# A change to a kernel

A Trainium2 kernel in Tile. Each change is traced through the code before it is run; then its result is given, and at the end why.

## The inputs

From the reference program:

~~~python
D_MODEL = 1024
BATCH = 1
SEQ = 512
DEPTH = 2
CHUNK = 128
N_MIXERS = 2
N_SGU_LAYERS = (DEPTH + 1) // 2
N_RET_LAYERS = DEPTH // 2
EPS = 1e-6
SGU_WIDTH = D_MODEL
SGU_GROUPS = 8
SGU_GROUP_DIM = SGU_WIDTH // SGU_GROUPS
RET_HEADS = 4
RET_QK_DIM = D_MODEL // RET_HEADS
RET_V_DIM = 2 * D_MODEL // RET_HEADS
RET_QK_WIDTH = RET_HEADS * RET_QK_DIM
RET_V_WIDTH = RET_HEADS * RET_V_DIM
RET_IN_WIDTH = 2 * RET_QK_WIDTH + 2 * RET_V_WIDTH
ROPE_BASE = 10000.0
FFN_HIDDEN = -(-8 * D_MODEL // (3 * 256)) * 256
kernel_name = "hybrid_sgu_retention_trunk"
_drawn_inputs = setup_inputs
def setup_inputs(seed: int = 0) -> dict:
    key = jax.random.key(seed)
    ks = jax.random.split(key, 16)
    f32 = jnp.float32
    def nrm(k, shape, scale):
        return jax.random.normal(k, shape, f32) * scale
    na, nb = N_SGU_LAYERS, N_RET_LAYERS
    x = jax.random.normal(ks[0], (BATCH, SEQ, D_MODEL), f32)
    positions = jnp.broadcast_to(jnp.arange(SEQ, dtype=jnp.int32), (BATCH, SEQ))
    return {
        "x": x,
        "positions": positions,
        "mix_norm_g": 1.0 + nrm(ks[1], (DEPTH, D_MODEL), 0.02),
        "ffn_norm_g": 1.0 + nrm(ks[2], (DEPTH, D_MODEL), 0.02),
        "final_norm_g": 1.0 + nrm(ks[3], (D_MODEL,), 0.02),
        "sgu_w_in": nrm(ks[4], (na, D_MODEL, 2 * SGU_WIDTH), D_MODEL ** -0.5),
        "sgu_w_s": nrm(ks[5], (na, SGU_GROUPS, CHUNK, CHUNK), CHUNK ** -0.5),
        "sgu_b_s": 1.0 + nrm(ks[6], (na, SGU_GROUPS, CHUNK), 0.02),
        "sgu_ln_g": 1.0 + nrm(ks[7], (na, SGU_WIDTH), 0.02),
        "sgu_ln_b": nrm(ks[8], (na, SGU_WIDTH), 0.02),
        "sgu_w_out": nrm(ks[9], (na, SGU_WIDTH, D_MODEL), SGU_WIDTH ** -0.5),
        "ret_w_in": nrm(ks[10], (nb, D_MODEL, RET_IN_WIDTH), D_MODEL ** -0.5),
        "ret_gn_g": 1.0 + nrm(ks[11], (nb, RET_V_WIDTH), 0.02),
        "ret_w_out": nrm(ks[12], (nb, RET_V_WIDTH, D_MODEL), RET_V_WIDTH ** -0.5),
        "ffn_w_gu": nrm(ks[13], (DEPTH, D_MODEL, 2 * FFN_HIDDEN), D_MODEL ** -0.5),
        "ffn_w_down": nrm(ks[14], (DEPTH, FFN_HIDDEN, D_MODEL), FFN_HIDDEN ** -0.5),
    }
def setup_inputs(seed=0):
    import zlib
    import numpy as np
    out = dict(_drawn_inputs(seed))
    spreads = {}
    factors = {'ffn_norm_g': 2.939,
     'final_norm_g': 3.003,
     'sgu_b_s': 3.881,
     'sgu_ln_g': 5.808,
     'sgu_ln_b': 6.458,
     'ret_gn_g': 7.015}
    for name, (base, spread) in spreads.items():
        noise = np.random.default_rng([zlib.crc32(name.encode()), seed]).standard_normal(out[name].shape)
        drawn = base * np.exp(spread * noise) if base else spread * noise
        out[name] = __import__('jax').numpy.asarray(drawn.astype(out[name].dtype))
    for name, factor in factors.items():
        out[name] = (out[name] * factor).astype(out[name].dtype)
    return out
~~~

## The kernel

This version passes the check below. Parts that the changes do not touch are left out, as marked.

~~~python
from contextlib import ExitStack
import concourse.bass as bass
import concourse.tile as tile
from concourse import mybir
from concourse.masks import make_identity
from concourse._compat import with_exitstack
F32 = mybir.dt.float32
F32R = mybir.dt.float32r
I32 = mybir.dt.int32
AF = mybir.ActivationFunctionType
ALU = mybir.AluOpType
PSUM = bass.MemoryType.PSUM
P = 128
T = 512
D = 1024
NC = T // P
KD = D // P
FF = 2816
KF = FF // P
HEADS = 4
GROUPS = 8
WAKE = 5
PREP = 5
FETCH = 8
ADD = 8
STEP = 3
LOAD = 3
HIGH = 6
SUM = 7
N_GEN = 38
N_TMP = 5
L6 = 0
L4 = 0
EPS = 1e-6
INV2PI = 0.15915494309189535
TWOPI = 6.283185307179586
def inv2pi_parts():
    parts, rest, bit = [], INV2PI_EXACT, 14
    for _ in range(5):
        whole = rest >> (EXACT_BITS - bit)
        parts.append(float(whole) * 2.0 ** -bit)
        rest -= whole << (EXACT_BITS - bit)
        bit += 12
    return parts
EXACT_BITS = 96
INV2PI_EXACT = 0x28BE60DB9391054A7F09D5F4
class Job:
    def __init__(self, run, steps=(), work=True):
        self.run, self.steps, self.work = run, list(steps), work
class Chain:
    going = []
    def __init__(self, *steps):
        self.steps = list(steps)
        self.step()
        Chain.going.append(self)
    def step(self):
        if self.steps:
            self.steps.pop(0)()
    def finish(self):
        while self.steps:
            self.step()
    @staticmethod
    def all_step():
        going, Chain.going = Chain.going, []
        for c in going:
            c.step()
        Chain.going = [c for c in going + Chain.going if c.steps]
def pipeline(jobs):
    weighted = [j for j in jobs if j.steps]
    leads = sorted({n for j in weighted for n, _ in j.steps})
    at = dict.fromkeys(leads, 0)
    done = 0
    for job in jobs:
        for n in leads if done else leads[::-1]:
            while at[n] < min(len(weighted), done + n):
                for m, step in weighted[at[n]].steps:
                    if m == n:
                        step()
                at[n] += 1
        if job.steps:
            done += 1
        if job.work:
            Chain.all_step()
        job.run()
@with_exitstack
def trunk(ctx, tc, x, positions, mix_g, ffn_g, fin_g, sgu_w_in, sgu_w_s, sgu_b_s, sgu_ln_g, sgu_ln_b,
          sgu_w_out, ret_w_in, ret_gn_g, ret_w_out, ffn_w_gu, ffn_w_down, invf, decay, out):
    nc = tc.nc
    const = ctx.enter_context(tc.tile_pool(name="const", bufs=1))
    xpool = ctx.enter_context(tc.tile_pool(name="xpool", bufs=1))
    gen = ctx.enter_context(tc.tile_pool(name="gen", bufs=N_GEN))
    xp = ctx.enter_context(tc.tile_pool(name="xp", bufs=2))
    tmp = ctx.enter_context(tc.tile_pool(name="tmp", bufs=N_TMP))
    small = ctx.enter_context(tc.tile_pool(name="small", bufs=2))
    psp = ctx.enter_context(tc.tile_pool(name="psp", bufs=1, space=PSUM))
    W2 = 2 * T
    H = T // 2
    def G(name, dtype=F32, shape=(P, 2, T)):
        return gen.tile(list(shape), dtype, tag="g", name=name)
    def XT(name, shape=(P, KD, T)):
        return xp.tile(list(shape), F32R, tag="x", name=name)
    def TMP(name):
        return tmp.tile([P, T], F32, tag="t", name=name)
    ps_free = [0, 1, 2, 3]
    ps_held = []
    def PS(name, shape=(P, 2, T)):
        s = ps_free.pop(0)
        t = psp.tile(list(shape), F32, tag=f"ps{s}", name=name)
        ps_held.append((t, s))
        return t
    def done(*tiles):
        for t in tiles:
            i = next(i for i, (u, _) in enumerate(ps_held) if u is t)
            ps_free.append(ps_held.pop(i)[1])
    def f32(t):
        return t.bitcast(F32)
    jobs = []
    def then(fn, work=False):
        jobs.append(Job(fn, work=work))
    late = []
    def late_one():
        if late:
            late.pop(0)()
    ident = const.tile([P, P], F32, name="ident")
    make_identity(nc, ident)
    ones = const.tile([P, P], F32, name="ones")
    nc.gpsimd.memset(ones, 1.0)
    eps = const.tile([P, 1], F32, name="eps")
    nc.gpsimd.memset(eps, EPS)
    onesr = const.tile([P, P], F32R, name="onesr")
    nc.vector.tensor_copy(onesr, ones)
    nc.scalar.activation(const.tile([P, 1], F32, name="first"), ones[:, 0:1], AF.Gelu_apprx_tanh)
    wake = PS("wake")
    for _ in range(WAKE):
        nc.tensor.matmul(wake[:, 0, 0:P], ones, ones, start=True, stop=True)
    done(wake)
    rows_in = {}
    def load_rows(queue, name, *srcs):
        n = sum(w.shape[0] * w.shape[1] for w in srcs) // P
        rows_in[name] = const.tile([n, P], F32, name=f"{name}_rows")
        r = 0
        for w in srcs:
            k = w.shape[0] * w.shape[1] // P
            queue.dma_start(rows_in[name][r:r + k], w.rearrange("l (m p) -> (l m) p", p=P))
            r += k
    def rows_to_cols(name):
        n = rows_in[name].shape[0]
        ps = PS(f"{name}_ps")
        nc.tensor.transpose(ps[:, 0, 0:n], rows_in[name], ident[0:n, 0:n])
        cols = const.tile([P, n], F32, name=f"{name}_cols")
        nc.vector.tensor_copy(cols, ps[:, 0, 0:n])
        done(ps)
        return lambda m: cols[:, m:m + 1]
    def fetch_tile(name, w, k0, nk, slices):
        wr = G(f"wr_{name}")
        c = 0
        for c0, n in slices:
            src = w[k0 * P:(k0 + nk) * P, c0:c0 + n].rearrange("(a p) n -> p a n", p=P)
            nc.sync.dma_start(wr[:, 0:nk, c:c + n], src)
            c += n
        return wr
    def halves(src, name, nk=2, cols=None):
        wh, wl = G(f"wh_{name}", F32R), G(f"wl_{name}", F32R)
        h, l, s = wh[:, 0:nk, :], wl[:, 0:nk, :], src[:, 0:nk, :]
        def high():
            if cols is None:
                nc.scalar.activation(h, s, AF.Copy)
            else:
                for a in range(nk):
                    nc.scalar.activation(h[:, a, :], s[:, a, :], AF.Copy, scale=cols[a])
        def low():
            if cols is None:
                nc.vector.tensor_tensor(l, s, f32(h), ALU.subtract)
            else:
                for a in range(nk):
                    nc.vector.scalar_tensor_tensor(l[:, a, :], s[:, a, :], cols[a], f32(h[:, a, :]), ALU.mult, ALU.subtract)
        return (wh, wl), high, low
    class Weights:
        def __init__(self, name, w, k0, slices, col_of=None):
            self.name, self.w, self.k0, self.slices = name, w, k0, slices
            self.cols = None if col_of is None else [col_of(k0 + a) for a in range(2)]
        def fetch(self):
            self.raw = fetch_tile(self.name, self.w, self.k0, 2, self.slices)
        def high(self):
            (self.h, self.l), high, self.low = halves(self.raw, self.name, 2, self.cols)
            high()
        def job(self, run):
            return Job(run, [(FETCH, self.fetch), (HIGH, self.high), (PREP, lambda: self.low())])
    def three(o, ah, al, bh, bl, start, stop):
        nc.tensor.matmul(o, ah, bh, start=start, stop=False, skip_group_check=True)
        nc.tensor.matmul(o, ah, bl, start=False, stop=False, skip_group_check=True)
        nc.tensor.matmul(o, al, bh, start=False, stop=stop, skip_group_check=True)
    xn = {}
    X = xpool.tile([P, NC, D], F32, name="X")
    def project_t(name, w, slices, evac, col_of=None, halves=False, mid=None):
        ws = [Weights(f"{name}_{kp}", w, 2 * kp, slices, col_of) for kp in range(KD // 2)]
        ps = []
        def run(kp, t0, t1):
            if not ps:
                ps.extend(PS(f"ps_{name}_{i}") for i in range(2))
            for m in range(4):
                o = ps[m // 2][:, m % 2, t0:t1]
                for a in range(2):
                    k = 2 * kp + a
                    sl = slice(m * P, (m + 1) * P)
                    first = k == 0 and (t1 == T)
                    three(o, ws[kp].h[:, a, sl], ws[kp].l[:, a, sl], xn["h"][:, k, t0:t1], xn["l"][:, k, t0:t1],
                          first, k == KD - 1)
        for kp in range(KD // 2):
            if halves:
                jobs.append(ws[kp].job(lambda kp=kp: run(kp, H, T)))
                if kp in (0, 2):
                    then(late_one)
            else:
                jobs.append(ws[kp].job(lambda kp=kp: run(kp, 0, T)))
            if mid and kp in mid:
                then(mid[kp])
        rest = []
        if halves:
            for kp in range(KD // 2):
                rest.append(Job(lambda kp=kp: run(kp, 0, H)))
                if mid and ("h", kp) in mid:
                    rest.append(Job(mid["h", kp], work=False))
        rest.append(Job(lambda: (evac(ps), done(*ps)), work=False))
        if not halves:
            jobs.extend(rest)
        return rest
    def project_n(name, w, slices, evac, col_of=None):
        ws = [Weights(f"{name}_{kp}", w, 2 * kp, slices, col_of) for kp in range(KD // 2)]
        ps = []
        def run(kp):
            if not ps:
                ps.extend(PS(f"ps_{name}_{i}") for i in range(2))
            for c in range(NC):
                natural_step(ps[c // 2][:, c % 2, :], c, kp, (ws[kp].h, ws[kp].l))
        for kp in range(KD // 2):
            jobs.append(ws[kp].job(lambda kp=kp: run(kp)))
        then(lambda: (evac(ps), done(*ps)))
    def natural_step(o, c, kp, w):
        wh, wl = w
        for a in range(2):
            k = 2 * kp + a
            sl = slice(c * P, (c + 1) * P)
            three(o, xn["h"][:, k, sl], xn["l"][:, k, sl], wh[:, a, :], wl[:, a, :], k == 0, k == KD - 1)
    ORDER = ("P1", "P7", "P6", "Q4", "P5", "P2", "P3")
    LATER = ("P1", "P7", "P6", "P2", "P5", "Q4", "P3")
    BLOCKS = {"P1": ("11",), "P7": ("22", "12"), "P6": ("22", "12", "11"), "Q4": ("22", "12", "11", "21"),
              "P5": ("12", "11"), "P2": ("21",), "P3": ("22",)}
    FROM = {"P6": "P7", "Q4": "P6"}
    def seven(name, w, groups, c1, c2, A, evac, mid=None, look=3, turned=False, order=ORDER, dma=(), onto=(),
              between=()):
        later = {"P6": L6, "Q4": L4} if "P6" in onto else {}
        steps = [(g, s, min(2, len(up) - s)) for g, (up, low) in enumerate(groups) for s in range(0, len(up), 2)]
        chain = {"P1": "X", "P7": "Y", "P6": "X", "Q4": "Y", "P5": "X", "P2": "Z", "P3": "X"}
        asks = [(p, g) for p in order for g in range(len(groups))]
        raw = {}
        parts = {}
        acc = {}
        def source(b, g, s, nk):
            k0 = groups[g][int(b[0]) - 1][s]
            c0 = (c1, c2)[int(b[1]) - 1]
            return w[k0 * P:(k0 + nk) * P, c0:c0 + T].rearrange("(a p) n -> p a n", p=P)
        def load(p, b, g, s, nk):
            raw[p, b, g, s] = G(f"wr_{name}_{p}{b}_{g}_{s}")
            nc.sync.dma_start(raw[p, b, g, s][:, 0:nk, :], source(b, g, s, nk))
        def add(p, b, g, s, nk):
            nc.gpsimd.dma_start(raw[p, 0, g, s][:, 0:nk, :], source(b, g, s, nk), accum_op=ALU.add)
        def fetch(p, g, s, nk):
            bs = BLOCKS[p]
            def first():
                load(p, bs[0], g, s, nk)
                raw[p, 0, g, s] = raw[p, bs[0], g, s]
            def second(b):
                return lambda: load(p, b, g, s, nk)
            if p in dma:
                n = len(bs) - 1
                return [(ADD + STEP * (n - 1) + LOAD, first)] + [
                    (ADD + STEP * (n - 1 - i), lambda b=b: add(p, b, g, s, nk)) for i, b in enumerate(bs[1:])]
            if p in FROM:
                return [(FETCH, second("21"))] if p == "Q4" and p not in onto else []
            if p == "P5":
                return [(FETCH, first)]
            return [(FETCH, first)] + [(FETCH, second(b)) for b in bs[1:]]
        def prepare(p, g, s, nk):
            lows = {}
            def plus(a, b):
                a, b = raw[a][:, 0:nk, :], raw[b][:, 0:nk, :]
                nc.vector.tensor_tensor(a, a, b, ALU.add)
            def total():
                if p in FROM:
                    raw[p, 0, g, s] = raw[FROM[p], 0, g, s]
                if p == "P7":
                    plus((p, 0, g, s), (p, "12", g, s))
                elif p == "P5":
                    plus((p, 0, g, s), ("P1", "11", g, s))
                elif p == "P6" and p not in onto:
                    plus((p, 0, g, s), ("P1", "11", g, s))
                elif p == "Q4" and p not in onto:
                    plus((p, 0, g, s), (p, "21", g, s))
            def high():
                parts[p, g, s], high_, lows[0] = halves(raw[p, 0, g, s], f"{name}_{p}_{g}_{s}", nk)
                high_()
            def low():
                lows[0]()
                for q in onto:
                    if FROM[q] == p:
                        add(p, BLOCKS[q][-1], g, s, nk)
            return ([] if p in dma else [(SUM, total)]) + [(HIGH, high), (PREP, low)]
        opens = ("P1", "P7", "P2")
        closes = ("Q4", "P2", "P3")
        chain = {"P1": "X", "P7": "Y", "P6": "X", "Q4": "Y", "P5": "X", "P2": "Z", "P3": "X"}
        def matmuls(p, g, s, nk, c):
            o = acc[chain[p]]
            ah, al = A(p, g)
            wh, wl = parts[p, g, s]
            cs = slice(c * P, (c + 1) * P)
            first = p in opens and (g, s) == steps[0][0:2]
            last = p in closes and (g, s, nk) == steps[-1]
            if not turned:
                for a in range(nk):
                    three(o[:, c, :], ah[:, s + a, cs], al[:, s + a, cs], wh[:, a, :], wl[:, a, :],
                          first and a == 0, last and a == nk - 1)
                return
            for m in (2 * c, 2 * c + 1):
                ms = slice(m * P, (m + 1) * P)
                for a in range(nk):
                    three(o[:, m, :], wh[:, a, ms], wl[:, a, ms], ah[:, s + a, :], al[:, s + a, :],
                          first and a == 0 and m == 2 * c, last and a == nk - 1)
        def run(i):
            p, (g, s, nk) = order[i // len(steps)], steps[i % len(steps)]
            if p in opens and i % len(steps) == 0:
                acc[chain[p]] = PS(f"{chain[p]}_{name}", (P, 4, H) if turned else (P, 2, T))
            if s == 0:
                j = asks.index((p, g))
                for q in asks[j:j + look]:
                    A(*q, ask=True)
            n = i % len(steps)
            if p != order[-1]:
                for c in range(2):
                    matmuls(p, g, s, nk, c)
                if n == len(steps) - 1:
                    evac(p, acc, None)
                    if p in closes:
                        done(acc[chain[p]])
            elif n < len(steps) - 2:
                for c in range(2):
                    matmuls(p, g, s, nk, c)
            elif n == len(steps) - 1:
                for c in range(2):
                    for st_ in steps[-2:]:
                        matmuls(p, *st_, c)
                    evac(p, acc, c)
                done(acc["X"])
            if mid and (p, n) in mid:
                mid[p, n]()
        for i in range(len(order) * len(steps)):
            p, st_ = order[i // len(steps)], steps[i % len(steps)]
            jobs.append(Job(lambda i=i: run(i), [(n - later.get(p, 0), step) for n, step in fetch(p, *st_) + prepare(p, *st_)]))
            if p == order[0] and i % len(steps) == len(steps) - 1:
                jobs.extend(between)
    def rows(k0, n):
        return [(list(range(k0, k0 + n // 2)), list(range(k0 + n // 2, k0 + n)))]
    def combos(name, quarter, sizes):
        made = {}
        sums = {}
        def new(n, g, dtype=F32):
            return G(f"{name}_{n}_{g}", dtype, (P, 4, H))[:, 0:sizes[g], :]
        def summed(n, g, a, b, op, dst=None):
            sums[n, g] = new(n, g) if dst is None else sums[dst, g]
            nc.vector.tensor_tensor(sums[n, g], a, b, op)
        def A(p, g, ask=False):
            if (p, g) not in made:
                sign = -1.0 if p in ("P5", "P3") else 1.0
                h, l = new(f"{p}h", g, F32R), new(f"{p}l", g, F32R)
                def src():
                    if p in ("P1", "Q4", "P2"):
                        return quarter(g, *{"P1": (0, 0), "Q4": (1, 1), "P2": (0, 1)}[p])
                    return sums[{"P7": "S3", "P6": "S2", "P5": "S1", "P3": "S2"}[p], g]
                def total():
                    if p == "P7":
                        summed("S3", g, quarter(g, 0, 0), quarter(g, 1, 0), ALU.subtract)
                    elif p == "P6":
                        summed("S1", g, quarter(g, 1, 0), quarter(g, 1, 1), ALU.subtract)
                        summed("S2", g, sums["S1", g], quarter(g, 0, 0), ALU.subtract)
                    elif p == "P3":
                        summed("S4", g, sums["S2", g], quarter(g, 0, 1), ALU.add, "S2")
                def high():
                    nc.scalar.activation(h, src(), AF.Copy, scale=sign)
                def low():
                    if sign == 1.0:
                        nc.vector.tensor_tensor(l, src(), f32(h), ALU.subtract)
                    else:
                        nc.vector.scalar_tensor_tensor(l, src(), sign, f32(h), ALU.mult, ALU.subtract)
                made[p, g] = Chain(*([total] if p in ("P7", "P6", "P3") else []), high, low), (h, l)
            chain, hl = made[p, g]
            if not ask:
                chain.finish()
            return hl
        return A
    def into_x(name, w, groups, A, ready=None, mid=None, look=3, halves=(0, 1)):
        norm = chunk_norm(name, ready) if ready else None
        def plus(i, j, ps, op, cs=(0, 1)):
            c0 = 2 * halves[i]
            q = X[:, c0 + cs[0]:c0 + cs[-1] + 1, j * T:(j + 1) * T]
            nc.vector.tensor_tensor(q, q, ps[:, cs[0]:cs[-1] + 1, :], op)
        def evac(p, acc, c):
            if p == "P1":
                t, q = G(f"s1_{name}"), X[:, 2 * halves[0]:2 * halves[0] + 2, 0:T]
                Chain(lambda: nc.scalar.activation(t, acc["X"], AF.Copy), lambda: nc.vector.tensor_tensor(q, q, t, ALU.add))
            elif p == "P7":
                plus(1, 1, acc["Y"], ALU.subtract)
            elif p == "P6":
                plus(1, 0, acc["X"], ALU.add)
            elif p == "Q4":
                plus(1, 0, acc["Y"], ALU.add)
                if norm:
                    norm(3, 0)
                    norm(2, 0)
            elif p == "P5" and norm:
                for k in (1, 0):
                    plus(1, 1, acc["X"], ALU.subtract, (k,))
                    norm(2 + k, 1)
            elif p == "P5":
                plus(1, 1, acc["X"], ALU.subtract)
            elif p == "P2":
                plus(0, 0, acc["Z"], ALU.add)
                if norm:
                    norm(0, 0)
                    norm(1, 0)
            elif norm:
                plus(0, 1, acc["X"], ALU.subtract, (c,))
                norm(c, 1)
            elif c == 1:
                plus(0, 1, acc["X"], ALU.subtract)
        mid = dict(mid or {})
        n = sum((len(up) + 1) // 2 for up, low in groups)
        if norm:
            for at in (("P2", n - 2), ("P2", n - 1)):
                mid[at] = late_one
        if n > 2:
            seven(name, w, groups, 0, T, A, evac, mid, look, dma=("P7",), onto=("P6", "Q4"))
        else:
            seven(name, w, groups, 0, T, A, evac, mid, look, order=LATER, dma=("P7", "P5"), onto=("Q4",))
    def last_rows(name, w, raws, ready, mid=None):
        where = [(r, a) for r, (get, ks) in enumerate(raws) for a in range(len(ks))]
        tiles = [k for get, ks in raws for k in ks]
        kt = len(where)
        hl = {}
        ps = {}
        def left(r, i):
            if (r, i) not in hl:
                get, ks = raws[r]
                h, l = (G(f"{name}_{q}{r}_{i}", F32R, (P, 4, H))[:, 0:len(ks), :] for q in "hl")
                src = get(i)[:, 0:len(ks), :]
                nc.scalar.activation(h, src, AF.Copy)
                nc.vector.tensor_tensor(l, src, f32(h), ALU.subtract)
                hl[r, i] = h, l
            return hl[r, i]
        ws = {(kp, j): Weights(f"{name}_{kp}_{j}", w, tiles[2 * kp], ((j * T, T),), None)
              for kp in range(kt // 2) for j in range(2)}
        def step(kp, j, c):
            if c not in ps:
                ps[c] = PS(f"ps_{name}_{c}")
            for a in range(2):
                k = 2 * kp + a
                r, i = where[k]
                h, l = left(r, c // 2)
                cs = slice((c % 2) * P, (c % 2 + 1) * P)
                wt = ws[kp, j]
                three(ps[c][:, j, :], h[:, i, cs], l[:, i, cs], wt.h[:, a, :], wt.l[:, a, :], k == 0, k == kt - 1)
        n_all = kt // 2 - 2
        for kp in range(n_all):
            for j in range(2):
                t = ws[kp, j]
                jobs.append(t.job(lambda kp=kp, j=j: [step(kp, j, c) for c in (3, 2, 1, 0)]))
                if mid and (kp, j) in mid:
                    then(mid[kp, j])
        norm = chunk_norm(name, ready)
        def chunk(c, kps, js):
            for j in js:
                for kp in kps:
                    step(kp, j, c)
        def add(c, j=None):
            if j is None:
                nc.vector.tensor_tensor(X[:, c, :], X[:, c, :], ps[c].rearrange("p j n -> p (j n)"), ALU.add)
            else:
                xj = X[:, c, j * T:(j + 1) * T]
                nc.vector.tensor_tensor(xj, xj, ps[c][:, j, :], ALU.add)
            if c > 0 or j == 1:
                done(ps[c])
            norm(c, j)
        def start(kp, j):
            left(where[2 * kp][0], 1)
            step(kp, j, 3)
            left(where[2 * kp][0], 0)
        ends = list(range(n_all, kt // 2))
        for j in range(2):
            for kp in ends:
                t = ws[kp, j]
                jobs.append(t.job(lambda kp=kp, j=j: start(kp, j)))
        then(lambda: add(3))
        for c in (2, 1, 0):
            then(lambda c=c: chunk(c, ends, (0,)), True)
            if c == 0:
                then(lambda: add(0, 0))
            if c < 2:
                then(late_one)
            then(lambda c=c: chunk(c, ends, (1,)), True)
            then(lambda c=c: add(c, 1 if c == 0 else None))
    def rsqrt_cols(src, n, scale, name):
        def new(q, bufs=2):
            return small.tile([P, n], F32, tag=f"{q}{n}", name=f"{q}_{name}", bufs=bufs)
        a = new("ra")
        nc.vector.tensor_scalar(a, src, scale, EPS, ALU.mult, ALU.add)
        i = small.tile([P, n], I32, tag=f"ri{n}", name=f"ri_{name}", bufs=2)
        nc.vector.tensor_scalar(i, a.bitcast(I32), 1, None, ALU.logical_shift_right)
        y = new("ry", 4)
        nc.vector.tensor_scalar(y.bitcast(I32), i, -1.0, float(0x5F3759DF), ALU.mult, ALU.add)
        for s in range(3):
            t, u, z = new("rt"), new("ru"), new("ry", 4)
            nc.vector.tensor_tensor(t, y, y, ALU.mult)
            nc.vector.scalar_tensor_tensor(u, t, -0.5, a, ALU.mult, ALU.mult)
            nc.vector.scalar_tensor_tensor(z, u, 1.5, y, ALU.add, ALU.mult)
            y = z
        return y
    def rows_of(cols, dst, name):
        ch = small.tile([P, NC], F32R, tag="ch", name=f"ch_{name}")
        nc.vector.tensor_copy(ch, cols)
        cl = small.tile([P, NC], F32R, tag="cl", name=f"cl_{name}")
        nc.vector.tensor_tensor(cl, cols, f32(ch), ALU.subtract)
        ps = PS(f"rp_{name}")
        for i, part in enumerate((ch, cl)):
            dg = tmp.tile([P, NC, P], F32R, tag="t", name=f"dg{i}_{name}")
            nc.vector.tensor_tensor(
                dg, ident[:, None, :].to_broadcast([P, NC, P]), f32(part)[:, :, None].to_broadcast([P, NC, P]), ALU.mult)
            nc.tensor.matmul(ps[:, 0, :], onesr, dg.rearrange("p c t -> p (c t)"), start=(i == 0), stop=(i == 1))
        nc.vector.tensor_copy(dst, ps[:, 0, :])
        done(ps)
    def gain_tile(name, g):
        t = G(name, F32, (P, D))
        nc.sync.dma_start(t, g.to_broadcast([P, D]))
        return t
    def chunk_norm(name, ready):
        ss = small.tile([P, NC], F32, tag="ss", name=f"ss_{name}")
        part = small.tile([P, 2 * NC], F32, tag="ss0", name=f"ss0_{name}")
        def norm(c, j=None):
            if j is None:
                sq = G(f"sq_{name}_{c}", F32, (P, D))
                nc.scalar.activation(sq, X[:, c, :], AF.Square, accum_out=ss[:, c:c + 1])
            else:
                sq = TMP(f"sq_{name}_{c}_{j}")
                both = part[:, 2 * c:2 * c + 2]
                nc.scalar.activation(sq, X[:, c, j * T:(j + 1) * T], AF.Square, accum_out=both[:, j:j + 1])
                if j == 0:
                    return
                nc.vector.tensor_tensor(ss[:, c:c + 1], both[:, 0:1], both[:, 1:2], ALU.add)
            ready(c, norm_factor(ss[:, c:c + 1], D, f"{name}_{c}"))
        return norm
    def norm_factor(ss, n, name):
        k = ss.shape[1]
        a, root, r, t, u, z = (small.tile([P, k], F32, tag=f"nf{k}{i}", name=f"nf{i}_{name}", bufs=4) for i in range(6))
        nc.scalar.activation(root, ss, AF.Sqrt, scale=1.0 / n, bias=eps)
        nc.vector.tensor_scalar(a, ss, 1.0 / n, EPS, ALU.mult, ALU.add)
        nc.vector.reciprocal(r, root)
        nc.vector.tensor_tensor(t, r, a, ALU.mult)
        nc.vector.tensor_tensor(t, t, r, ALU.mult)
        nc.vector.tensor_scalar(u, t, -0.5, 1.5, ALU.mult, ALU.add)
        nc.vector.tensor_tensor(z, u, r, ALU.mult)
        return z
    def turn(c, src, name):
        ps = PS(f"xT_{name}_{c}", (P, KD, P))
        for k in range(KD):
            nc.tensor.transpose(ps[:, k, :], src[:, k * P:(k + 1) * P], ident)
        if xn.get("name") != name:
            xn.update(name=name, h=XT(f"XH_{name}"), l=XT(f"XL_{name}"))
        cs = slice(c * P, (c + 1) * P)
        nc.scalar.activation(xn["h"][:, :, cs], ps, AF.Copy)
        nc.vector.tensor_tensor(xn["l"][:, :, cs], ps, f32(xn["h"][:, :, cs]), ALU.subtract)
        return ps
    def normed(name, g, more=None):
        gt = []
        def ready(c, r):
            if not gt:
                gt.append(gain_tile(f"g_{name}", g))
            xs = G(f"xs_{name}_{c}", F32, (P, D))
            nc.vector.scalar_tensor_tensor(xs, X[:, c, :], r, gt[0], ALU.mult, ALU.mult)
            def turn_late():
                with tc.high_priority():
                    ps = turn(c, xs, name)
                    if more is not None:
                        more(c, ps)
                done(ps)
            late.append(turn_late)
        return ready
    XR = {}
    def raw_copy(name):
        def copy(c, ps):
            if (name, c // 2) not in XR:
                XR[name, c // 2] = [G(f"xr_{name}_{c // 2}_{j}", F32, (P, 4, H)) for j in range(2)]
            cs = slice((c % 2) * P, (c % 2 + 1) * P)
            for j in range(2):
                nc.scalar.activation(XR[name, c // 2][j][:, :, cs], ps[:, 4 * j:4 * j + 4, :], AF.Copy)
        return copy
    def xA(name):
        made = {}
        def qr(i, j):
            return XR[name, 1 - i][j]
        s1 = []
        def A(p, g=0, ask=False):
            if p in ("P1", "P2", "Q4"):
                i, j = {"P1": (1, 0), "P2": (1, 1), "Q4": (0, 1)}[p]
                return tuple(xn[q][:, 4 * j:4 * j + 4, i * H:(i + 1) * H] for q in "hl")
            if p not in made:
                sign = -1.0 if p in ("P5", "P3") else 1.0
                h, l = (G(f"x{p}{q}_{name}", F32R, (P, 4, H)) for q in "hl")
                if p == "P6":
                    A("P5")
                elif p == "P3":
                    A("P6")
                s = G(f"x{p}_{name}", F32, (P, 4, H)) if p in ("P7", "P5") else s1[0]
                if p == "P5":
                    s1.append(s)
                def total():
                    a, b, op = {"P7": (qr(0, 0), qr(1, 0), ALU.subtract), "P5": (qr(1, 0), qr(1, 1), ALU.subtract),
                                "P6": (s, qr(0, 0), ALU.subtract), "P3": (s, qr(0, 1), ALU.add)}[p]
                    nc.vector.tensor_tensor(s, a, b, op)
                def high():
                    nc.scalar.activation(h, s, AF.Copy, scale=sign)
                def low():
                    nc.vector.scalar_tensor_tensor(l, s, sign, f32(h), ALU.mult, ALU.subtract)
                made[p] = Chain(total, high, low), (h, l)
            chain, hl = made[p]
            if not ask:
                chain.finish()
            return hl
        return A
    fin = []
    def finish(c, r):
        if not fin:
            fin.append(gain_tile("g_fin", fin_g[None, :]))
        for j in range(2):
            js = slice(j * T, (j + 1) * T)
            o = TMP(f"o{c}_{j}")
            nc.vector.scalar_tensor_tensor(o, X[:, c, js], r, fin[0][:, js], ALU.mult, ALU.mult)
            nc.sync.dma_start(out[c * P:(c + 1) * P, js], o)
    ss2 = small.tile([P, NC], F32, tag="ss2", name="ss2", bufs=1)
    w_in = sgu_w_in[0]
    def load_x(c):
        for j in range(2):
            nc.sync.dma_start(X[:, c, j * T:(j + 1) * T], x[c * P:(c + 1) * P, j * T:(j + 1) * T])
    def square_in(c):
        sq = G(f"xq{c}", F32, (P, D))
        if c == 0:
            nc.vector.scalar_tensor_tensor(sq, X[:, c, :], 1.0, X[:, c, :], ALU.mult, ALU.mult, accum_out=ss2[:, c:c + 1])
        else:
            nc.scalar.activation(sq, X[:, c, :], AF.Square, accum_out=ss2[:, c:c + 1])
# ... lines 657 to 675 left out
        for kp in range(i + 1):
# ... lines 677 to 682 left out
    st = [small.tile([P, 2, nc.vector.BN_STATS_DIM], F32, tag=f"bn{c}", name=f"bn{c}", bufs=1) for c in range(NC)]
    def activate_v(j, ps):
        for i in range(2):
            v[i][j] = G(f"v{i}_{j}")
            for a in range(2):
                c = 2 * i + a
                nc.scalar.activation(v[i][j][:, a, :], ps[i][:, a, :], AF.Gelu_apprx_tanh, scale=rc[:, c:c + 1])
                nc.vector.bn_stats(st[c][:, j, :], v[i][j][:, a, :])
    then(lambda: (activate_v(0, vps), done(*vps)))
    cos_t = [None]
    sin_t = [None]
    CS = const.tile([P, 2, T], F32, name="CS")
    def rotary_tables():
        pos = tmp.tile([P, T], I32, tag="t", name="pos")
        nc.sync.dma_start(pos, positions.to_broadcast([P, T]))
        inv = const.tile([P, 1], F32, name="inv")
# ... lines 699 to 710 left out
        def frac(t, o):
            n_terms[0] += 1
            n = tmp.tile([P, T], I32, tag="t", name=f"turn{n_terms[0]}")
            nc.vector.tensor_copy(n, t)
            nc.vector.tensor_tensor(o, t, n, ALU.subtract)
            return o
        def times(t, part, plus=None):
            n_terms[0] += 1
            o = TMP(f"turns{n_terms[0]}")
            if plus is None:
                nc.vector.tensor_scalar(o, t, part, None, ALU.mult)
            else:
                nc.vector.scalar_tensor_tensor(o, t, part, plus, ALU.mult, ALU.add)
            return o
# ... lines 725 to 744 left out
    def gn_col(m):
        return gain_col(m)
    def lng_col(g):
        return gain_col(16 + g)
    def lnb_col(g):
        return gain_col(24 + g)
# ... lines 751 to 755 left out
    R = G("R0")[:, 0, :]
    def prepare_mix():
        ps = PS("wsT", (P, GROUPS, P))
        for g in range(GROUPS):
            nc.tensor.transpose(ps[:, g, :], wsn[:, g, :], ident)
        nc.vector.tensor_copy(wst, ps)
        done(ps)
        nc.gpsimd.affine_select(
            out=wst, in_=wst, compare_op=ALU.is_ge, fill=0.0, base=0,
            pattern=[[0, GROUPS], [1, P]], channel_multiplier=-1)
    def prepare_bias():
        ps = PS("rowsum", (P, GROUPS, P))
        for j in range(2):
            nc.tensor.matmul(ps[:, 4 * j:4 * j + 4, :], ones, wst[:, 4 * j:4 * j + 4, :], start=True, stop=True)
        for g in range(GROUPS):
            nc.vector.scalar_tensor_tensor(add_b[:, g, :], ps[:, g, :], lnb_col(g), add_b[:, g, :], ALU.mult, ALU.add)
        done(ps)
    def normalize_v():
        mv = small.tile([P, NC, 2], F32, tag="mv", name="mv", bufs=1)
        for c in range(NC):
            nc.vector.bn_aggr(mv[:, c, :], st[c].rearrange("p j s -> p (j s)"))
        rs = rsqrt_cols(mv[:, :, 1], NC, 1.0, "ln")
        for j in range(2):
            for c in range(NC):
                vc = v[c // 2][j][:, c % 2, :]
                nc.vector.tensor_scalar(vc, vc, mv[:, c, 0:1], rs[:, c:c + 1], ALU.subtract, ALU.mult)
    def after_v1(ps):
        rows_of(rc, R, "n0")
        activate_v(1, ps)
        normalize_v()
        prepare_mix()
    rotary = rotary_tables()
    def turn_tables():
        next(rotary, None)
# ... lines 790 to 792 left out
    def gate_u(j, ps):
        yq[j] = [G(f"y{j}_{i}", F32, (P, 4, H)) for i in range(2)]
        for i in range(4):
            g = 4 * j + i
            t = TMP(f"ur{g}")
            nc.vector.tensor_tensor(t, ps[i // 2][:, i % 2, :], R, ALU.mult)
            u = TMP(f"u{g}")
            nc.scalar.activation(u, t, AF.Gelu_apprx_tanh)
            for h in range(2):
                hs = slice(h * H, (h + 1) * H)
                nc.vector.tensor_tensor(yq[j][h][:, i, :], u[:, hs], mx[g // 2][:, g % 2, hs], ALU.mult)
# ... lines 804 to 823 left out
    def feed_forward(l, ready):
# ... lines 825 to 829 left out
        def hidden(u, i):
            gates[u].finish()
            return hq[u][i]
        xparts = xA(f"f{l}")
        def first_evac(ps):
            sl = G(f"silu{l}_l")
            nc.scalar.activation(sl, ps[0], AF.Silu)
            e = G(f"hf{l}")
            nc.vector.tensor_tensor(e, sl, ps[1], ALU.mult)
            first.append(e)
        def gather():
            he.extend([[G(f"he{l}_{a}_{i}", F32, (P, 4, H)) for i in range(2)] for a in range(2)])
            for a in range(2):
                for i in range(2):
                    nc.scalar.activation(he[a][i][:, 2, :], first[0][:, a, i * H:(i + 1) * H], AF.Copy)
        def unit(u, mid=None, between=()):
            st_ = {}
            def copy(key, src):
                st_[key] = G(f"{key}_{l}_{u}", F32, (P, 4, H))
                nc.scalar.activation(st_[key], src, AF.Copy)
            def product(i, r, g, parts):
                for ms, part in parts:
                    dst = he[part][i][:, 0:2, :] if u == 4 else hq[u][i][:, ms, :]
                    nc.vector.scalar_tensor_tensor(dst, r[:, ms, :], -1.0, g[:, ms, :], ALU.mult, ALU.mult)
            def evac(p, acc, c):
# ... lines 855 to 871 left out
                elif p == "P3":
                    product(1, acc["X"], st_["s1"], [(slice(2 * c, 2 * c + 2), c)])
            seven(f"gu{l}_{u}", w, rows(0, KD), u * T, FF + u * T, xparts, evac, mid, turned=True, order=LATER, dma=("P7",), onto=("Q4",),
                  between=between)
        t = [list(range(4 * u, 4 * u + 4)) for u in range(5)]
        A = [combos(f"h{l}_0", lambda g, i, j: hidden(j, 1 - i), (4,)),
             combos(f"h{l}_1", lambda g, i, j: he[j][i][:, 0:3, :] if g else hidden(2 + j, i), (4, 3))]
        rest = project_t(f"gl{l}", w, ((20 * P, 2 * P), (FF + 20 * P, 2 * P)), first_evac, halves=True,
                  mid={("h", 0): lambda: xparts("P5", ask=True), ("h", 1): lambda: xparts("P7", ask=True), ("h", 2): lambda: xparts("P6", ask=True),
                       ("h", 3): lambda: xparts("P3", ask=True)})
        unit(0, between=rest)
        unit(1, {("P2", 1): lambda: A[0]("P1", 0, ask=True), ("P5", 0): lambda: A[0]("P7", 0, ask=True), ("P3", 1): lambda: A[0]("P6", 0, ask=True)})
        into_x(f"dn{l}_0", ffn_w_down[l], [(t[0], t[1])], A[0], halves=(1, 0))
        unit(2, {**{(p, 0): turn_tables for p in LATER}, ("P3", 1): turn_tables} if l == 0 else None)
        unit(3)
        unit(4, {("P2", 1): lambda: A[1]("P1", 0, ask=True), ("P5", 0): lambda: A[1]("P7", 0, ask=True), ("P3", 1): lambda: A[1]("P6", 0, ask=True)})
        into_x(f"dn{l}_1", ffn_w_down[l], [(t[2], t[3]), ([16, 17, 20], [18, 19, 21])], A[1], ready, look=5)
    feed_forward(0, normed("r", mix_g[1:2], raw_copy("r")))
    xparts = xA("r")
    rw = ret_w_in[0]
    zq = [[None, None] for _ in range(HEADS)]
    def rotate(ps, name):
        cb = CS[:, 0:1, :].to_broadcast([P, 2, T])
        sb = CS[:, 1:2, :].to_broadcast([P, 2, T])
        tc_, ts_ = G(f"tc_{name}"), G(f"ts_{name}")
        nc.vector.tensor_tensor(tc_, ps, cb, ALU.mult)
        nc.vector.tensor_tensor(ts_, ps, sb, ALU.mult)
        def rest():
            nc.vector.tensor_tensor(tc_[:, 0, :], tc_[:, 0, :], ts_[:, 1, :], ALU.subtract)
            nc.vector.tensor_tensor(tc_[:, 1, :], tc_[:, 1, :], ts_[:, 0, :], ALU.add)
        h, l = G(f"{name}h", F32R), G(f"{name}l", F32R)
        return (h, l), (rest, lambda: nc.scalar.activation(h, tc_, AF.Copy),
                        lambda: nc.vector.tensor_tensor(l, tc_, f32(h), ALU.subtract))
    OFF = (0, 512, 0, 896)
    def head(hd):
        st_ = {}
        ready = []
        def after_qk(ps):
            dec = TMP(f"dec{hd}")
            nc.sync.dma_start(dec, decay[hd])
            q, k = rotate(ps[0], f"q{hd}"), rotate(ps[1], f"k{hd}")
            st_["qk"] = [dec, q, k]
        def rotated(i):
            hl, steps = st_["qk"][1 + i]
            st_["qk"][1 + i] = hl, Chain(*steps)
        def ready_to_score():
            st_["s"] = [(G(f"{n}{hd}", F32R, (P, W2)), const.tile([P, H], F32R, tag=n, name=f"{n}2_{hd}")) for n in ("sh", "sl")]
# ... lines 919 to 965 left out
        def values():
# ... lines 967 to 969 left out
            ss = small.tile([P, NC], F32, tag="oss", name=f"oss{hd}")
# ... lines 971 to 987 left out
        def turn_z():
            for i in (1, 0):
                zq[hd][i] = G(f"z{hd}_{i}", F32, (P, 4, H))
                ps = PS(f"zT{hd}_{i}", (P, 4, H))
                for m in range(4):
                    for a in range(2):
                        nc.tensor.transpose(ps[:, m, a * P:(a + 1) * P], st_["g", i][:, a, m * P:(m + 1) * P], ident)
                for m in range(4):
                    nc.scalar.activation(zq[hd][i][:, m, :], ps[:, m, :], AF.Copy, scale=gn_col(4 * hd + m))
                done(ps)
        def first(mid):
            return project_t(f"qk{hd}", rw, ((hd * 256, 256), (D + hd * 256, 256)), after_qk, halves=(hd == 0), mid=mid)
        def second(mid=None, between=()):
            seven(f"vg{hd}", rw, rows(0, KD), 2 * D + hd * T, 4 * D + hd * T, xparts, evac,
                  {("P7", 0) if hd == 0 else ("P1", 1): lambda: rotated(0), ("P7", 1): lambda: rotated(1),
                   ("P2", 1): lambda: (ready_to_score(), scores(0), scores(1)),
                   ("P5", 1): lambda: (scores(2), scores(3)), **(mid or {})}, order=LATER, dma=("P7", "P5"), onto=("Q4",),
                  between=between)
            if hd < 3:
                then(values)
        return first, second, turn_z, values
    outA = combos("z", lambda g, i, j: zq[2 * g + j][i], (4, 4))
# ... lines 1010 to 1021 left out
    feed_forward(1, finish)
    pipeline(jobs)
_INS = ["x", "positions", "mix_norm_g", "ffn_norm_g", "final_norm_g", "sgu_w_in", "sgu_w_s", "sgu_b_s", "sgu_ln_g",
        "sgu_ln_b", "sgu_w_out", "ret_w_in", "ret_gn_g", "ret_w_out", "ffn_w_gu", "ffn_w_down"]
def _constants():
    import numpy as np
    half = 128
    invf = (1.0 / (10000.0 ** (np.arange(half) / half))).astype(np.float32).reshape(half, 1)
    log_gamma = np.log1p(-(2.0 ** (-5.0 - np.arange(HEADS)))).astype(np.float32).astype(np.float64)
    diff = (np.arange(T)[None, :] - np.arange(P)[:, None]).astype(np.float64)
    table = np.where(diff >= 0, np.exp(log_gamma[:, None, None] * np.maximum(diff, 0.0)), 0.0) / 16.0
    return {"invf": invf, "decay": table.astype(np.float32)}
def kernel(**inputs):
# ... lines 1035 to 1042 left out
    args = [nc.dram_tensor(n, a.shape, mybir.dt.from_np(a.dtype), kind="ExternalInput").ap() for n, a in arrays.items()]
    args.append(nc.dram_tensor("out_0", (T, D), F32, kind="ExternalOutput").ap())
# ... lines 1045 to 1049 left out
~~~

## The check

Each version is built for the chip and then run in the instruction-level simulator with its race detector on. The run must end, and the outputs must be finite and agree with the reference within bounds. A version can fail by a data race, a semaphore race, a deadlock, NaN or inf, wrong values, a read of memory that it has not written, or a refusal by the build. The simulator fills memory that was never written with NaN and refuses most reads of bytes that still belong to an earlier tile. Tile gives a tile its slot at its first write; tiles of one tag take their slots in the order in which the code first writes them, while other ready work may be reordered; a deadlock over slots is found when the kernel is built. The race detector takes semaphore waits and drains, with what follows from them, as order. Queue order serves between TensorE's matmuls and transposes, except in the row-tile case below; on another engine it does not order a compute instruction's write after an earlier compute instruction's read, whatever the distance. It also counts as data races, when nothing orders them, two engines on one PSUM bank and 32-partition quadrant, reads included; two matmuls from different row tiles of one tiling mode into one bank and quadrant; and two Pool instructions in which different Q7 cores both read or both write the same 16 partitions, the cores being counted from each operand's start partition. A wait on an engine's compute instruction covers its earlier compute instructions. Most reads of SBUF or PSUM bytes last written under another tensor's name are refused, padding included.

## Change 1, to the kernel above

~~~diff
--- before.py
+++ after.py
@@ -31,6 +31,7 @@
 N_TMP = 5
 L6 = 0
 L4 = 0
+KP0 = 1
 EPS = 1e-6
 INV2PI = 0.15915494309189535
 TWOPI = 6.283185307179586
@@ -209,7 +210,7 @@
         for kp in range(KD // 2):
             if halves:
                 jobs.append(ws[kp].job(lambda kp=kp: run(kp, H, T)))
-                if kp in (0, 2):
+                if kp == KP0:
                     then(late_one)
             else:
                 jobs.append(ws[kp].job(lambda kp=kp: run(kp, 0, T)))
@@ -356,8 +357,11 @@
         for i in range(len(order) * len(steps)):
             p, st_ = order[i // len(steps)], steps[i % len(steps)]
             jobs.append(Job(lambda i=i: run(i), [(n - later.get(p, 0), step) for n, step in fetch(p, *st_) + prepare(p, *st_)]))
-            if p == order[0] and i % len(steps) == len(steps) - 1:
-                jobs.extend(between)
+            if between and p == order[0]:
+                if i == 0:
+                    then(late_one)
+                if i == len(steps) - 1:
+                    jobs.extend(between)
     def rows(k0, n):
         return [(list(range(k0, k0 + n // 2)), list(range(k0 + n // 2, k0 + n)))]
     def combos(name, quarter, sizes):
~~~

### Trace

1. The diff, hunk by hunk.
 - `KP0 = 1`: a host constant that names no buffer.
 - `project_t` with `halves`: `if kp in (0, 2)` becomes `if kp == KP0`. One `late_one` instead of two. A popped `turn_late` takes a PSUM tile `xT_...`, and writes xn h/l and, through `more`, the XR tiles (tag "g", shape (128, 4, 256)).
 - `seven`: when `between` is given, a `late_one` job follows job i == 0, and `between` follows job len(steps)-1 of order[0].

2. Which turns move? At the seam from dn0_1 to the retention layer, `into_x` has groups (4,4) and (3,3), so n = 4 and ORDER applies. P5's evac calls norm(3,1) and then norm(2,1), queueing turns 3 and 2. `mid` at ("P2", 2) and ("P2", 3) pops both. P3's evac calls norm(0,1) and norm(1,1), queueing turns 0 and 1. Formerly kp 0 popped turn 0 and kp 2 popped turn 1. Now kp 1 pops turn 0, and turn 1 waits for the pop inside `seven`.
 At the seam from `last_rows`, turns are queued 3, 2, 1, 0; the two `late_one` calls with c < 2 pop 3 and 2. Turn 1 now goes at kp 1, and turn 0 inside `seven`.

3. Does `project_t` itself read a chunk that is not turned? The four jobs run(kp, H, T) read columns 256 to 511, chunks 2 and 3, both turned. The jobs run(kp, 0, H) sit in `rest`, which is placed after job 1 of P1, so after the second pop. This closes on the job order.

4. Do P1's matmuls read a missing chunk? In `xA`, P1 gives (i, j) = (1, 0), that is `xn[q][:, 0:4, 256:512]`: chunks 2 and 3 again. With rows(0, 8), steps are (0,0,2) and (0,2,2), so len(steps) = 2. Jobs run in the order P1 step 0, pop, P1 step 1, rest. The matmuls are sound.

5. Is there a PSUM tile for the turn inside P1? `ps_free` has four entries. The projection holds two, as `done(*ps)` is at the end of rest, and P1's X holds one. The turn takes the fourth and returns it. `pop(0)` does not meet an empty list. Four tags of 4 KiB per partition fill the 16 KiB that the Trainium skill gives for PSUM, and each tile has its own pair of banks.

6. What else does job 0 of P1 execute? `if s == 0:` with j = 0 runs `for q in asks[j:j + look]: A(*q, ask=True)`. look is 3 and LATER begins P1, P7, P6, so P7 and P6 are asked in job 0, before the new pop.

7. Does asking emit anything? `Chain.__init__` calls `self.step()`, so P7's `total` is emitted at once: tensor_tensor of `qr(0, 0)` and `qr(1, 0)`, which are XR[name, 1][0] and XR[name, 0][0], over all 256 columns. XR[name, 0][0] is written by `raw_copy`, columns 0:128 from chunk 0 and 128:256 from chunk 1. At the retention seam only turn 0 has been emitted, so 128:256 is unwritten. At the other seam it is 0:128.

8. Does asking P6 add to it? `if p == "P6": A("P5")` has ask False, so P5's chain is made and finished on the spot: `qr(1, 0)` minus `qr(1, 1)`, again the half-written XR[name, 0] tiles. The "h" asks in `rest` come later and find the chains already made.

9. Could Tile order the read after the late write? Dependencies follow the order in which accesses are traced. The copy is traced in the job after job 0, so it becomes a write after that read, and `tc.high_priority()` cannot carry it past the dependency. The tile exists, as the write of the chunk turned first gave it a slot, so no missing key stops the build. The half holds whatever the slot held: one of 38 recycled "g" slots, with an earlier tile's bytes, or NaN.

10. Could hidden lines pop the missing turn earlier? The job list around head 0 is partly left out, as are lines of `feed_forward`. In the printed path from `project_t` through `unit(0, between=rest)` to `seven`, only the two `late_one` calls named remain, and both seams meet the same fault. The SGU seam's queue is not fully printed.

11. Weighing: PSUM count, matmul columns and rest order hold. The early sums for P7 and P5 read half of XR[name, 0] before its writer on every schedule. The forecast is a refused read of bytes that the tile has not written, ahead of any numerical effect.

Verdict before the run: it reads memory that it has not written, or goes out of bounds (chance of passing: 4 in 100).

### Result

The version read memory that it had not written, or went out of bounds.

~~~text
RuntimeError: Attempt to read data for sbuf tensor xr_f0_0_0_1411 (id: 239) accessed memory that's potentially conflicting with
  - xs_f0_3_1179 (line 100, id: 205)
~~~

## Trying a fix

Steps 6 to 9 found it. `xr_f0_0_0_1411` is `XR["f0", 0][0]`, at the seam into `feed_forward(0)`; `xs_f0_3_1179` is an earlier "g" tile whose bytes its unwritten half still holds. The pop must precede job 0's asks.

~~~diff
--- before.py
+++ after.py
@@ -357,8 +357,8 @@
         for i in range(len(order) * len(steps)):
             p, st_ = order[i // len(steps)], steps[i % len(steps)]
+            if between and i == 0:
+                then(late_one)
             jobs.append(Job(lambda i=i: run(i), [(n - later.get(p, 0), step) for n, step in fetch(p, *st_) + prepare(p, *st_)]))
             if between and p == order[0]:
-                if i == 0:
-                    then(late_one)
                 if i == len(steps) - 1:
                     jobs.extend(between)
~~~

The last turn now writes its half of the XR tiles before job 0 of P1 asks P7 and P6. One pop stays at kp 1 and one in `seven`. The turn takes a third PSUM tile beside the projection's two, before X is held. Its xs slot is released earlier than in the failing version, which did build, so a slot deadlock is unlikely. The left-out lines around head 0 are the remaining risk. Chance of passing: 88 in 100.

The patched version passed the check.

The pass confirms the order now built: both turns are traced before P1's job 0 asks P7 and P6, at each seam that uses `between`; the patched version was not run on a chip. The patch cures the fault and adds no wait of its own. It gives up the change's place for the second turn, between P1's two steps: the pop now stands ahead of P1's first matmuls. The pop at `KP0` stays.

## Why change 1 failed

The deciding rule comes from the code and the stated check: an ask that makes a chain emits that chain's first step, here a read of the XR tiles. `Chain.__init__` steps at once, so a producer traced after the asking job can only be ordered behind that read. Before the change the pops at kp 0 and kp 2 of `project_t` both stood ahead of job 0 of P1, and so ahead of its asks. A chip would be harmed: by the code's order the sums take stale bytes, on every schedule.

The trace in hindsight. The forecast before the run was right, by the right cause; steps 6, 7 and 9 decided it. The result settles the doubt in step 9 between an earlier tile's bytes and NaN: the former. It also shows the fault at the SGU seam that step 10 left open. Steps 2 and 7 worked out the queues of the retention seam and the `last_rows` seam from printed lines. The call of `last_rows` is not printed, so whether the seam into `f0` is that one cannot be told. The calls of head 0's `first` and `second` are not printed either, so that the retention seam meets the same fault, as steps 7 and 10 say, rests on left-out lines; the message shows only the seam into `f0`.

One detail of step 8 is false: the "h" asks in `rest` find the chains of P5, P7 and P6 already made, but not P3's, since look 3 from P1 reaches only P7 and P6, so `xparts("P3", ask=True)` makes that chain. The verdict does not rest on it.

To carry over. When a producer job is moved later between jobs, check the look-ahead requests in the job before it: a chain whose constructor emits its first step at once may read a tile that is only half written.
